# A change to a kernel

A Trainium2 kernel in raw Bass. Each change is traced through the code before it is run; then its result is given, and at the end why.

## The inputs

From the reference program:

~~~python
D_MODEL = 1024
BATCH = 1
SEQ = 512
DEPTH = 1
D_MIX = D_MODEL
ATTN_HEAD_DIM = 64
ATTN_HEADS = (D_MIX // 2) // ATTN_HEAD_DIM
ATTN_KV_HEADS = 2
ATTN_WIDTH = ATTN_HEADS * ATTN_HEAD_DIM
ATTN_KV_WIDTH = ATTN_KV_HEADS * ATTN_HEAD_DIM
WINDOW = 128
BLOCK = 128
ROPE_THETA = 10000.0
GLA_HEADS = 4
GLA_WIDTH = D_MIX - ATTN_WIDTH
GLA_DV = GLA_WIDTH // GLA_HEADS
GLA_DK = GLA_DV // 2
GLA_QK_WIDTH = GLA_HEADS * GLA_DK
GLA_GATE_RANK = 16
GLA_GATE_TAU = 16.0
GLA_CHUNK = 64
D_FF = 2816
PLE_DIM = 256
EPS = 1e-6
IN_SIZES = (ATTN_WIDTH, ATTN_KV_WIDTH, ATTN_KV_WIDTH,
            GLA_QK_WIDTH, GLA_QK_WIDTH, GLA_WIDTH, GLA_GATE_RANK, GLA_WIDTH)
D_IN = sum(IN_SIZES)
DEPTH_2 = 2
CHUNK = 64
Q_BLOCK = 128
ROPE_THETA_2 = 500000.0
ROPE_FRACTION = 4
NORM_EPS = 1e-6
N_MIXERS = 2
DIFF_HEAD_DIM = 64
DIFF_HEADS = D_MODEL // (2 * DIFF_HEAD_DIM)
DIFF_V_DIM = 2 * DIFF_HEAD_DIM
DSA_HEAD_DIM = 64
DSA_HEADS = D_MODEL // DSA_HEAD_DIM
DSA_Q_RANK = D_MODEL // 4
def setup_inputs(seed=0):
    out = dict(first_inputs(seed))
    for name, value in second_inputs(seed + 1).items():
        if name != "x":
            out[name + "_2"] = value
    return out
def setup_inputs(seed=0):
    import zlib
    import numpy as np
    out = dict(_drawn_inputs(seed))
    spreads = {}
    factors = {'q_norm': 7.131,
     'k_norm': 6.378,
     'attn_sinks': 7.237,
     'gla_b_gate': 2.745,
     'ple_gate_norm': 4.716,
     'norm_mix_2': 2.681,
     'norm_mlp_2': 2.733,
     'diff_q_norm_2': 5.074,
     'diff_k_norm_2': 5.011,
     'diff_lam_k1_2': 6.801,
     'diff_subln_2': 4.07,
     'dsa_cq_norm_2': 7.723,
     'dsa_q_norm_2': 8.0,
     'dsa_k_norm_2': 8.0}
    for name, (base, spread) in spreads.items():
        noise = np.random.default_rng([zlib.crc32(name.encode()), seed]).standard_normal(out[name].shape)
        drawn = base * np.exp(spread * noise) if base else spread * noise
        out[name] = __import__('jax').numpy.asarray(drawn.astype(out[name].dtype))
    for name, factor in factors.items():
        out[name] = (out[name] * factor).astype(out[name].dtype)
    return out
~~~

## The kernel

This version passes the check below. Parts that the changes do not touch are left out, as marked.

~~~python
from contextlib import ExitStack
import math
import numpy as np
import concourse.bass as bass
from concourse import mybir
F32 = mybir.dt.float32
F32R = mybir.dt.float32r
BF16 = mybir.dt.bfloat16
I32 = mybir.dt.int32
U8 = mybir.dt.uint8
ALU = mybir.AluOpType
ACT = mybir.ActivationFunctionType
AX = mybir.AxisListType
P = 128
D = 1024
S = 512
KT = D // P
NT = S // P
BC = 256
EPS = 1e-6
BIG = 1e30
HD = 64
# ... lines 23 to 31 left out
PAIR_UNITS = [(g, n) for g in range(KT) for n in (3, 1, 2, 0)]
G_FFN1, G_MIX, G_FFN2, G_PLEG, G_PLE, G_MIX0, G_MLP0, G_MIX1, G_MLP1 = range(0, 72, 8)
G_QN, G_KN, G_GLA, G_DQ, G_DK, G_SUB, G_SQ, G_SK, G_CQ, G_BG, G_LQ, G_LK, G_SINK = (
    72, 73, 74, 75, 76, 77, 78, 79, 80, 82, 84, 85, 86)
G_ROWS = 87
# ... lines 37 to 41 left out
    sel = np.zeros((P, 2 * KT + 2, 16), np.float32)
# ... lines 43 to 47 left out
    spread = np.zeros((P, KT * P), np.float32)
# ... lines 49 to 53 left out
        for rot, half in ((rot1, 32), (rot2, 8)):
# ... lines 55 to 63 left out
    qi, kj = p[:, None], np.arange(2 * P)[None]
    rel = kj - P - qi
    band = np.where((rel <= 0) & (rel > -P), 0, -BIG).astype(np.float32)
    first = np.where(kj < P, -BIG, band).astype(np.float32)
# ... lines 68 to 79 left out
    at, n = {}, 0
# ... lines 81 to 98 left out
def program(nc, io, out):
    at = plan()
    NB = at["end"]
    ctx = ExitStack()
    with ctx:
# ... lines 104 to 106 left out
        def sem(name):
            if name not in sems:
                sems[name] = ctx.enter_context(nc.semaphore(name))
            return sems[name]
# ... lines 111 to 117 left out
        KB = KT * S * 4
# ... lines 119 to 127 left out
        xg2_hi, xg2_lo, h2_hi, h2_lo, free_x2, free_h2 = h_hi, h_lo, xg_hi, xg_lo, free_h, free_x
        level = alias("level", [P, 8, P], U8, 2 * KB + 14 * S * 4)
        wgu = alias("wgu", [16, 256], F32, 2 * KB + 15 * S * 4)
        rstd = alias("rstd", [P, S], F32, 4 * KB)
        rstd_tok = sb("rstd_tok", [P, NT])
        buf_a = sb("buf_a", [P, 2, S])
        buf_b = sb("buf_b", [P, 2, S])
        buf_c = sb("buf_c", [P, 2, S])
        buf_d = sb("buf_d", [P, 2, S])
        ssq = alias("ssq", [P, S], F32, 4 * KB + S * 4)
        sq = alias("sq", [P, 2, S], F32, 4 * KB + 2 * S * 4)
        rs_hi = [alias(f"rs_hi{i}", [P, S], F32R, 4 * KB + (1 - i) * S * 4) for i in range(2)]
        rs_lo = [alias(f"rs_lo{i}", [P, S], F32R, 4 * KB + (2 + i) * S * 4) for i in range(2)]
        cos_t = sb("cos_t", [P, S])
        sin_t = sb("sin_t", [P, S])
        arena_at = nc.sbuf_base() if callable(nc.sbuf_base) else nc.sbuf_base
        arena = sb("arena", [P, 10752])
        p_hi = nc.alloc_sbuf_tensor_at("p_hi", [P, 2, S], F32R, offset=arena_at + 9728 * 4)
        p_lo = nc.alloc_sbuf_tensor_at("p_lo", [P, 2, S], F32R, offset=arena_at)
        gains = sb("gains", [P, G_ROWS])
        gcol = sb("gcol", [P, 8])
        ident = sb("ident", [P, P])
        ident_bf = sb("ident_bf", [P, P], BF16)
        sel = sb("sel", [P, 2 * KT + 2, 16])
        spread = sb("spread", [P, KT * P], F32R)
        rot = sb("rot", [P, 2, P])
        inv = sb("inv", [P, 2])
        mask_bf = sb("mask_bf", [P, 5 * P], BF16)
        mean = sb("mean", [P, P])
        eps = sb("eps", [P, 1])
        one = sb("one", [P, 1])
# ... lines 159 to 166 stand in the diff
                return sem("pairs" + kind), v + (per if name == "a3" else 0)
            users = (NORM if kind in ("_sq", "_msq", "_bc", "_nrm", "_rms", "_rs") else
                     ROPE if kind in ("_rot", "_sin", "_cos") else
                     SPLIT if kind == "_hi" else ("gla",) if kind == "_pre" else tuple(TILES))
            each = (lambda n: 1) if kind in ("_rms", "_rs") else TILES.get
            return sem("norm" + kind), v + sum(each(n) for n in users[:users.index(name)])
        def rows(w, k0, nk):
            return w[P * k0:P * (k0 + nk), :].rearrange("(k p) f -> p k f", p=P)
        def wait_lo(e, c, j=0):
            e.wait_ge(sem("lo_done"), 2 * j + (c + 1))
        def load(e, c, j, src, nk=KT, cols=BC):
            if c >= 2 or not isinstance(j, int):
                e.wait_ge(sem("lo_done"), 2 * j + (c - 1))
            dst = w_raw[:, c % 2, :].rearrange("p (k f) -> p k f", f=BC)[:, 0:nk, 0:cols]
            e.dma_start(dst, src).then_inc(sem(f"landed{c % 2}"), 16)
# ... lines 182 to 186 left out
        def hi(e, c, j=0):
            if c >= NB:
                return
            e.wait_ge(sem(f"landed{c % 2}"), 16 * j + 16 * (c // 2 + 1))
            if c >= 2:
                e.wait_ge(sem("pe_blk"), 2 * j + (c - 1))
            n = used(c)
            e.activation(w_hi[:, c % 2, 0:n], w_raw[:, c % 2, 0:n], ACT.Copy).then_inc(sem("hi_done"), 1)
        def lo(e, c, j=0):
            if c >= NB:
                return
            e.wait_ge(sem("hi_done"), 2 * j + (c + 1))
            n = used(c)
            e.tensor_tensor(w_lo[:, c % 2, 0:n], w_raw[:, c % 2, 0:n], w_hi[:, c % 2, 0:n].bitcast(F32),
                            ALU.subtract).then_inc(sem("lo_done"), 1)
        def two(c, m):
# ... lines 203 to 208 stand in the diff
            tok = io["x"].rearrange("a (n p) d -> p (a n) d", p=P)
            xin = arena[:, 0:4096].rearrange("p (n d) -> p n d", n=NT)
            stack = buf_d[:, 0, 0:P]
# ... lines 212 to 278 left out
                    sp.wait_ge(sem("pe_blk"), at["mix"])
                    sp.dma_start(wgu[:], io["gla_w_gate_up"][0]).then_inc(sem("mix_const"), 16)
                    sp.dma_start(free_h[:, 12:14, :].rearrange("p a c -> p (a c)"), io["c_level"]).then_inc(sem("mix_const"), 16)
            def plain(name, w, nblocks, nk=KT, off=0, first=0):
                c, v = at[name] + off, rows(w, 0, nk)
                for i in range(first, nblocks):
                    load(sp, c + i, 0, v[:, :, i * BC:(i + 1) * BC], nk=nk)
            plain("wout1", io["w_out"][0], 2)
            kk, kswap = arena[:, 2048:2560], arena[:, 2560:3072]
# ... lines 288 to 291 left out
            sp.wait_ge(sem("pe_blk"), at["wout1"] + 1)
            sp.dma_start(arena[:, 0:1024].rearrange("p (n d) -> p n d", n=NT),
                         io["p"].rearrange("l a (n p) d -> p (l a n) d", p=P)).then_inc(sem("p_in"), 16)
            sp.dma_start(arena[0:1, 1024:1536].bitcast(I32), io["positions_2"]).then_inc(sem("p_in"), 16)
            def load_proj():
                c = at["proj"]
                sp.wait_ge(sem("lo_done"), c - 1)
                sp.dma_start(w_raw[:, c % 2, :].rearrange("p (k f) -> p k f", k=2),
# ... lines 300 to 306 stand in the diff
            uq, uqi = rows(io["dsa_w_uq_2"][0], 0, 2), rows(io["dsa_w_uq_idx_2"][0], 0, 2)
            k0, v0 = 256, 1280
            ki = arena[:, 10240:10752]
            dsa_blocks = ([(v, 0, 256, KT), (v, 2304, 72, KT), (v, k0, BC, KT), (v, k0 + BC, BC, KT), (uqi, 0, BC, 2),
                           (uqi, BC, BC, 2), (v, k0 + 2 * BC, BC, KT), (v, k0 + 3 * BC, BC, KT)]
                          + [(uq, i * BC, BC, 2) for i in range(4)] + [(v, v0 + i * BC, BC, KT) for i in range(4)])
# ... lines 313 to 326 left out
        rs16 = [ssq[0:16, :], rstd[0:16, :]]
# ... lines 328 to 331 left out
        gq = arena[:, 3584:4608].rearrange("p (k t) -> p k t", t=S)
# ... lines 333 to 339 left out
        k2 = arena[:, 0:4096].rearrange("p (k t) -> p k t", t=S)
        v2 = arena[:, 4096:8192].rearrange("p (n f) -> p n f", n=NT)
        q2 = free_h2[:, 0:KT, :]
        qi = arena[:, 8192:10240].rearrange("p (k t) -> p k t", t=S)
        ki = arena[:, 10240:10752]
        cq_hi, cq_lo = h2_lo[:, 0:2, :], h2_lo[:, 2:4, :]
        cq = free_h2[:, 12:14, :]
# ... lines 347 to 354 left out
        kl = [buf_b[:, :, :], free_x[:, 12:14, :]]
        dl = [buf_c[:, :, :], buf_d[:, :, :]]
        band_mask, first_mask, chunk_mask = mask_bf[:, 0:256], mask_bf[:, 256:512], mask_bf[:, 512:640]
        widx = sm[:, 32:64].rearrange("p (n h) -> p n h", n=NT)
        sinks = sm[:, 88:96]
        top8 = sm[:, 80:88]
# ... lines 361 to 379 stand in the diff
        @block.tensor
        def _(pe):
            def mm(out, lhsT, rhs, start=True, stop=True):
                return pe.matmul(out, lhsT, rhs, start=start, stop=stop)
            def mm3(out, w, a, first, last):
                mm(out, w[0], a[0], first, False)
                mm(out, w[0], a[1], False, False)
                return mm(out, w[1], a[0], False, last)
# ... lines 388 to 390 left out
                    pe.wait_ge(sem("evac"), 2 * j + (c - 1))
            def wtile(c, k, m, width=P):
                at0 = k * BC + m * P
                return w_hi[:, c % 2, at0:at0 + width], w_lo[:, c % 2, at0:at0 + width]
# ... lines 395 to 402 left out
                        last.then_inc(sem("pe_blk"), 1)
# ... lines 404 to 412 left out
                        last.then_inc(sem("pe_blk"), 1)
                    if after:
                        after(t)
            def tok_blk(c, after=None, a=(xg_hi, xg_lo)):
                begin(c)
                tok_part(c, 0, BC, 2, after, a)
            def xg_waits(p):
                return {k: [(sem("xg_done"), 8 * p + k + 1)] for k in range(KT)}
            def stats(p):
                pe.wait_ge(sem("ssq_done"), 7 * (p + 1))
                last = mm(bank[4], mean[:], ssq[:])
                if p in (1, 4, 6):
                    for t in range(NT):
                        last = mm(bank[5][:, t:t + 1], ssq[:, t * P:(t + 1) * P], mean[:, 0:1])
                last.then_inc(sem("ms"), 1)
# ... lines 428 to 449 left out
            def gn_stats(name, part=None):
                d = GN[name]
                for i in part or range(len(d["tiles"])):
                    z, o, grp, idx, g = d["tiles"][i]
                    pe.wait_ge(*use(name, "_sq", i + 1))
                    mm(bank[4 + grp][0:16, :], sel[:, d["sel"] * KT + idx, :], sq[:, i % 2, :], idx == 0,
                       idx == d["sizes"][grp] - 1).then_inc(use(name, "_msq")[0], 1)
# ... lines 457 to 462 left out
                z, o, grp, idx, g = GN[name]["tiles"][i]
# ... lines 464 to 471 left out
            def gn_apply(name, rope, first=0):
                for i in range(first, len(GN[name]["tiles"])):
                    gn_step(name, rope, i)
                if rope is not None:
                    rotate(name, rope, len(GN[name]["tiles"]) - 1)
# ... lines 477 to 510 left out
            pe.wait_ge(sem("evac"), c + 4)
# ... lines 512 to 520 left out
            pe.wait_ge(sem("evac"), c + 10)
# ... lines 522 to 606 left out
            def wout(name, p, waits):
                for i in range(4):
                    blk(at[name] + i, a=hidden(p), waits=waits if i == 0 else {})
# ... lines 610 to 616 left out
            def embed(g):
                if g == 0:
# ... lines 619 to 621 left out
                    for t in range(KT):
# ... lines 623 to 628 left out
                        last.then_inc(sem("proj_mm"), 1) if t < KT - 1 else last.then_inc(sem("pe_blk"), 1)
                else:
                    pe.wait_ge(sem("emb_ssq"), 7)
                    mm(bank[5], mean[:], emb_sum).then_inc(sem("emb_ms"), 1)
                    pe.wait_ge(sem("pos_f32"), 1)
                    mm(bank[7], mean[0:1, :], pos_row).then_inc(sem("pos_mm"), 1)
            ffn("ffn2", GROUPS1, 2, True, between=embed, before_down=p_transpose)
            blk(at["gate"], waits=xg_waits(3))
# ... lines 637 to 652 stand in the diff
                    g, n = units[u]
                    w = (n + 1) * P
                    if u >= 2:
                        pe.wait_ge(*use(name, "_exp", u - 1))
                    for cc in range(2):
                        hs = slice(HD * cc, HD * cc + HD)
                        mm(bank[2 * (u % 2) + cc][:, 0:w], q2[hs, g, n * P:(n + 1) * P], k2[hs, g, 0:w], True, False)
                    for cc in range(2):
                        dst = bank[2 * (u % 2) + cc]
# ... lines 662 to 683 left out
                def values(u):
# ... lines 685 to 688 left out
                    for J in range(n + 1):
                        for cc in range(2 if dsa else 1):
                            if dsa:
                                dst = bank[6 + g % 2][HD * cc:HD * cc + HD, n * P:(n + 1) * P]
                                v = v2[:, J, (2 * g + cc) * HD:(2 * g + cc + 1) * HD]
                            else:
                                dst, v = bank[6 + g % 2][:, n * P:(n + 1) * P], v2[:, J, g * P:(g + 1) * P]
                            last = mm(dst, v, free_x2[:, 8 + 2 * (u % 2) + cc, J * P:(J + 1) * P], J == 0, J == n)
                    last.then_inc(use(name, "_pv")[0], 1)
                scores(0)
                scores(1)
                for u in range(len(units)):
                    if u + 2 < len(units):
                        scores(u + 2)
                    transposes(u)
# ... lines 704 to 715 stand in the diff
                if i >= 2:
                    pe.wait_ge(*use("qi", "_sin", i - 1))
                else:
                    pe.wait_ge(*use("kx", "_out", 1))
                    pe.wait_ge(sem("evac"), c + 6)
                mm(bank[4 + i % 2], rot[:, 1, :], qi[:, i, :]).then_inc(use("qi", "_rot")[0], 1)
# ... lines 722 to 737 left out
            pe.wait_ge(sem("evac"), c + 2)
# ... lines 739 to 779 left out
            pe.wait_ge(sem("evac"), NB)
# ... lines 781 to 789 left out
        def _(act):
            def a(out_, in_, f, **kw):
                return act.activation(out_, in_, f, **kw)
# ... lines 793 to 797 left out
            def stats(p):
                act.wait_ge(sem("ms"), p + 1)
                last = a(rstd[:], bank[4], ACT.Sqrt, bias=eps[:])
                if p in (1, 4, 6):
                    last = a(rstd_tok[:], bank[5][:, 0:NT], ACT.Sqrt, bias=eps[:])
                last.then_inc(sem("rms"), 1)
# ... lines 804 to 812 left out
                            act.wait_ge(sem("evac"), 2 * j + (c + 1))
# ... lines 814 to 829 left out
                            act.wait_ge(sem("evac"), c + i + 1)
# ... lines 831 to 835 left out
            def gn_squares(name, part):
                for i in part:
                    if i >= 2:
                        act.wait_ge(*use(name, "_msq", i - 1))
                    a(sq[:, i % 2, :], GN[name]["tiles"][i][0], ACT.Square).then_inc(use(name, "_sq")[0], 1)
            def gn_stats(name):
                gn_squares(name, range(len(GN[name]["tiles"])))
                gn_rms(name)
            def gn_rms(name):
                d = GN[name]
                act.wait_ge(*use(name, "_msq", len(d["tiles"])))
                for grp in range(len(d["sizes"])):
                    last = a(rs16[grp], bank[4 + grp][0:16, :], ACT.Sqrt, bias=eps[0:16, :])
                last.then_inc(use(name, "_rms")[0], 1)
            def gn_split(name, dst, src, ready):
                for i, (z, o, grp, idx, g) in enumerate(GN[name]["tiles"]):
                    act.wait_ge(*use(name, ready, i + 1))
                    a(dst[:, o, :], src[:, i % 2, :], ACT.Copy).then_inc(use(name, "_hi")[0], 1)
# ... lines 854 to 876 left out
                    act.wait_ge(sem("evac"), c + i + 1)
# ... lines 878 to 886 left out
                act.wait_ge(sem("evac"), c + 9 + m)
# ... lines 888 to 941 left out
            def wout(name, p):
                c = at[name]
                for i in range(4):
                    act.wait_ge(sem("evac"), c + i + 1)
                    fin(p, 2 * i)
                    fin(p, 2 * i + 1)
                    hi(act, c + 2 + i)
# ... lines 949 to 960 left out
                            act.wait_ge(sem("pe_blk"), c + 1)
# ... lines 962 to 974 left out
            for i in range(4):
                act.wait_ge(sem("evac"), c + i + 1)
                a(sig[:, 2 * i:2 * i + 2, :], buf_a[:], ACT.Sigmoid).then_inc(sem("sig"), 1)
                hi(act, c + 2 + i)
# ... lines 979 to 993 stand in the diff
                    w, so = (units[u][1] + 1) * P, 8 * (u % 4)
                    act.wait_ge(*use(name, "_m", u + 1))
                    if u >= 3:
                        act.wait_ge(*use(name, "_t", u - 2))
                    for cc in range(2):
                        last = a(free_x2[:, 2 * (u % 3) + cc, 0:w], bank[2 * (u % 2) + cc][:, 0:w], ACT.Exp,
                                 bias=sm[:, so + cc:so + cc + 1], accum_out=sm[:, so + 2 + cc:so + 3 + cc])
                    last.then_inc(use(name, "_exp")[0], 1)
# ... lines 1002 to 1011 left out
                def out_tile(g):
# ... lines 1013 to 1015 left out
                    else:
                        a(q2[:, g, :], bank[6 + g % 2], ACT.Copy).then_inc(use(name, "_oc")[0], 1)
                exp(0)
                exp(1)
                for u, (g, n) in enumerate(units):
                    ptc(u)
                    if u + 2 < len(units):
                        exp(u + 2)
# ... lines 1024 to 1033 stand in the diff
            stats(6)
            def relus(n):
                for hh in range(8):
# ... lines 1037 to 1044 left out
                    act.wait_ge(sem("evac"), c + 1)
# ... lines 1046 to 1056 left out
                    act.wait_ge(sem("evac"), c + 8)
# ... lines 1058 to 1061 left out
                    act.wait_ge(sem("evac"), c + 9)
                    gn_squares("sq", range(6, 10))
                if i == 10:
                    act.wait_ge(sem("evac"), c + 10)
                    gn_squares("sq", range(10, 12))
                    act.wait_ge(sem("evac"), c + 11)
                    gn_squares("sq", range(12, 14))
                if i == 11:
                    act.wait_ge(sem("evac"), c + 12)
# ... lines 1071 to 1084 left out
        def _(dve):
            chain = [0]
            def link(ins):
                chain[0] += 1
                ins.then_inc(sem("dve_chain"), 1)
                dve.wait_ge(sem("dve_chain"), chain[0])
            def tt(o, x, y, op):
                return dve.tensor_tensor(o, x, y, op)
            def stt(o, x, s_, y, op0, op1):
                return dve.scalar_tensor_tensor(out=o, in0=x, scalar=s_, in1=y, op0=op0, op1=op1)
            def ts(o, x, s1, s2, op0, op1=None):
                if op1 is None:
                    return dve.tensor_scalar(o, x, s1, None, op0)
                return dve.tensor_scalar(o, x, s1, s2, op0, op1)
# ... lines 1099 to 1101 left out
                    ALU.mult, ALU.subtract).then_inc(sem("xg_done"), 1)
            def stats(p):
                dve.wait_ge(sem("rms"), p + 1)
                link(dve.reciprocal(rstd[:], rstd[:]))
                if p in (1, 4, 6):
                    link(dve.reciprocal(rstd_tok[:], rstd_tok[:]))
            def evac_scaled(c, dst, j=0, ms=(0, 1)):
                dve.wait_ge(sem("pe_blk"), 2 * j + (c + 1))
                for m in ms:
                    last = tt(dst[:, m, :], two(c, m), rstd[:], ALU.mult)
                last.then_inc(sem("evac"), 1)
            def evac_tok(c, dst, f0):
                dve.wait_ge(sem("pe_blk"), c + 1)
                for t in range(NT):
                    last = ts(dst[:, t, f0:f0 + BC], two(c, t // 2)[:, (t % 2) * BC:(t % 2 + 1) * BC],
                              rstd_tok[:, t:t + 1], None, ALU.mult)
                last.then_inc(sem("evac"), 1)
            def residual(c, i, scale, p_next):
                dve.wait_ge(sem("pe_blk"), c + i + 1)
# ... lines 1121 to 1123 left out
                last.then_inc(sem("evac"), 1)
# ... lines 1125 to 1141 left out
                            dve.wait_ge(sem("evac"), 2 * j + (c + 2))
# ... lines 1143 to 1152 left out
                                dve.wait_ge(sem("evac"), 2 * j + (c + s_ + 1))
# ... lines 1154 to 1166 left out
            def gn_rsqrt(name):
                dve.wait_ge(*use(name, "_rms", 1))
                for grp in range(len(GN[name]["sizes"])):
                    link(dve.memset(sq[:, grp, :], 0.0))
                    link(dve.reciprocal(sq[0:16, grp, :], rs16[grp]))
                    link(dve.tensor_copy(rs_hi[grp][:], sq[:, grp, :]))
                    last = tt(rs_lo[grp][:], sq[:, grp, :], rs_hi[grp][:].bitcast(F32), ALU.subtract)
                last.then_inc(use(name, "_rs")[0], 1)
            def gn_scale(name, i):
                z, o, grp, idx, g = GN[name]["tiles"][i]
# ... lines 1177 to 1195 left out
                tiles = GN[name]["tiles"]
# ... lines 1197 to 1207 left out
                for i, (z, o, grp, idx, g) in enumerate(GN[name]["tiles"]):
# ... lines 1209 to 1276 left out
            dve.wait_ge(sem("pe_blk"), c + 3)
# ... lines 1278 to 1280 left out
            last.then_inc(sem("evac"), 1)
            lo(dve, c + 4)
            dve.wait_ge(sem("pe_blk"), c + 4)
            tt(glr, two(c + 3, 0)[0:16, :], rstd[0:16, :], ALU.mult).then_inc(sem("evac"), 1)
# ... lines 1285 to 1422 left out
            for i in range(4):
# ... lines 1424 to 1426 left out
                link(tt(ei, ei, si, ALU.mult))
                for t in (2 * i, 2 * i + 1):
                    tt(x_res[:, t, :], x_res[:, t, :], emb[:, t, :], ALU.add).then_inc(sem("ple_x"), 1)
# ... lines 1430 to 1449 stand in the diff
                    w, so = (units[u][1] + 1) * P, 8 * (u % 4)
                    dve.wait_ge(*use(name, "_s", u + 1))
                    dve.tensor_reduce(sm[:, so:so + 2], psum[:, 2 * (u % 2):2 * (u % 2) + 2, 0:w], AX.X, ALU.max,
                                      negate=True).then_inc(use(name, "_m")[0], 1)
                def norm(u):
                    w, so = (units[u][1] + 1) * P, 8 * (u % 4)
                    dve.wait_ge(*use(name, "_exp", u + 1))
                    link(dve.reciprocal(sm[:, so + 4:so + 6], sm[:, so + 2:so + 4]))
                    p0, p1 = (free_x2[:, 2 * (u % 3) + cc, 0:w] for cc in range(2))
# ... lines 1459 to 1473 left out
                for u, (g, n) in enumerate(units):
                    norm(u)
                    if u + 2 < len(units):
                        smax(u + 2)
                    if dsa and u % NT == 1 and g >= 1:
# ... lines 1479 to 1486 stand in the diff
            c = at["dsa"]
            stats(6)
            def evac_copy(c, dst):
                dve.wait_ge(sem("pe_blk"), c + 1)
                for m in range(2):
                    last = dve.tensor_copy(dst[:, m, :], two(c, m))
                last.then_inc(sem("evac"), 1)
# ... lines 1494 to 1579 left out
        def _(pool):
            def add_squares(ready, done, r0, d0, dst):
                for t in range(1, KT):
                    pool.wait_ge(sem(ready), r0 + t + 1)
                    if t == 1:
                        ins = pool.tensor_tensor(dst, sq[:, 0, :], sq[:, 1, :], ALU.add)
                    else:
                        pool.wait_ge(sem(done), d0 + t - 1)
                        ins = pool.tensor_tensor(dst, dst, sq[:, t % 2, :], ALU.add)
# ... lines 1589 to 1602 left out
                    pool.tensor_tensor(GN["sq"]["tiles"][i][1], buf_b[:, i % 2, :], buf_c[:, i % 2, :],
                                       ALU.add).then_inc(use("sq", "_out")[0], 1)
# ... lines 1605 to 1613 left out
            def gn_cos(name):
                rope_cos(name, [buf_a[:, i % 2, :] for i in range(len(GN[name]["tiles"]))], "_nrm")
# ... lines 1616 to 1627 left out
            gla_q(8, dl[1], ql[1], part=slice(256, 512), e=10, s_=6)
            gla_q(9, dl[0], dl[0], part=slice(384, 512), e=11)
            fin(2)
            add_squares("emb_sq", "emb_ssq", 0, 0, emb_sum)
# ... lines 1632 to 1638 stand in the diff
            pool.wait_ge(*use("kx", "_out", 1))
            pool.wait_ge(sem("evac"), at["dsa"] + 6)
            rope_cos("qi", [qi[:, i, :] for i in range(4)], None)
# ... lines 1642 to 1653 left out
    arrays, io = {}, {}
# ... lines 1655 to 1657 left out
        io[name] = nc.dram_tensor("in_" + name, a.shape, mybir.dt.from_np(a.dtype), kind="ExternalInput").ap()
# ... lines 1659 to 1662 left out
~~~

## The check

Each version is built for the chip and then run in the instruction-level simulator with its race detector on. The run must end, and the outputs must be finite and agree with the reference within bounds. A version can fail by a data race, a semaphore race, a deadlock, NaN or inf, wrong values, a read of memory that it has not written, or a refusal by the build. The simulator fills memory that was never written with NaN and refuses most reads of bytes that still belong to an earlier tile.

## Change 1, to the kernel above

~~~diff
--- before.py
+++ after.py
@@ -159,8 +159,8 @@
         sm = sb("sm", [P, 96])
         psum = ctx.enter_context(nc.psum_tensor("psum", [P, 8, S], F32))
         bank = [psum[:, i, :] for i in range(8)]
-        TILES = {"gq": 5, "gla": 4, "dq": 16, "sub": 8, "cq": 2, "kx": 1, "qi": 4, "sq": 16}
-        ROPE, SPLIT, NORM = ("gq", "dq", "kx", "qi", "sq"), ("gla", "sub", "cq"), tuple(t for t in TILES if t != "qi")
+        TILES = {"gq": 5, "gla": 4, "cq": 2, "kx": 1, "qi": 4, "sq": 16}
+        ROPE, SPLIT, NORM = ("gq", "kx", "qi", "sq"), ("gla", "cq"), tuple(t for t in TILES if t != "qi")
         def use(name, kind, v=0):
             if name in ("a2", "a3"):
                 per = {"_oc": KT, "_hi": 0}.get(kind, KT * NT)
@@ -203,6 +203,8 @@
             return bank[2 * (c % 2) + m]
         def emb_bank(t):
             return two(at["proj"], t % 2) if t % 4 < 2 else bank[4 + t % 4]
+        DC = at["diff"]
+        DB, NB0 = 2 * (DC % 2), 2 * ((DC + 1) % 2)
         block = ctx.enter_context(nc.Block())
         @block.sync
         def _(sp):
@@ -300,7 +302,9 @@
                              rows(io["ple_w_proj"][0], 0, 2)).then_inc(sem(f"landed{c % 2}"), 16)
             ffn("ffn2", GROUPS1, io["ffn2_w_gate"][0], io["ffn2_w_up"][0], io["ffn2_w_down"][0], between=load_proj)
             plain("gate", io["ple_w_gate"][0], 4)
-            plain("diff", io["diff_w_in_2"][0], 12)
+            for b in range(12):
+                f0 = D * (b % 3) + BC * (b // 3)
+                load(sp, DC + b, 0, rows(io["diff_w_in_2"][0], 0, KT)[:, :, f0:f0 + BC])
             plain("wout2", io["diff_w_out_2"][0], 4)
             ffn("mlp0", GROUPS2, None, io["mlp_w1_2"][0], io["mlp_w2_2"][0])
             c, v = at["dsa"], rows(io["dsa_w_in_2"][0], 0, KT)
@@ -361,19 +365,40 @@
         GN = {
             "gq": dict(tiles=[(aq[:, t, :], aq[:, t, :], 0, t, gcol[:, 0:1]) for t in range(4)]
                        + [(ak, ak, 0, 4, gains[:, G_KN:G_KN + 1])], sel=0, sizes=[5]),
-            "dq": dict(tiles=[(q2[:, t, :], q2[:, t, :], 0, t, gcol[:, 1:2]) for t in range(KT)]
-                       + [(k2[:, t, :], k2[:, t, :], 1, t, gains[:, G_DK:G_DK + 1]) for t in range(KT)], sel=0, sizes=[8, 8]),
             "kx": dict(tiles=[(kw, ki, 0, 0, None)], sel=0, sizes=[1]),
             "sq": dict(tiles=[(k2[:, t, :], k2[:, t, :], 1, t, gains[:, G_SK:G_SK + 1]) for t in range(KT)]
                        + [(q2[:, t, :], q2[:, t, :], 0, t, gcol[:, 2:3]) for t in range(KT)], sel=0, sizes=[8, 8]),
             "gla": dict(tiles=[(gla_o[:, t, :], 4 + t, 0, t, gains[:, G_GLA:G_GLA + 1]) for t in range(4)], sel=1, sizes=[4]),
-            "sub": dict(tiles=[(q2[:, t, :], t, 0, t, gcol[:, 3:4]) for t in range(KT)], sel=1, sizes=[8]),
             "cq": dict(tiles=[(cq[:, t, :], t, 0, t, gains[:, G_CQ + t:G_CQ + t + 1]) for t in range(2)], sel=2, sizes=[2]),
         }
         def xg(p):
             return (xg_hi, xg_lo) if p < 4 else (xg2_hi, xg2_lo)
         def hidden(p):
             return (h_hi, h_lo) if p < 4 else (h2_hi, h2_lo)
+        UNIT0 = 54
+        p_buf = arena[:, 8192:10240].rearrange("p (b c t) -> p b c t", b=2, c=2)
+        pt_buf = [arena[:, 10240:10752], buf_d[:, 0, :]]
+        STEP_N = [4, 4, 6, 6, 2, 2]
+        def n_before(j):
+            return sum(STEP_N[:j])
+        def step_tile(j, x):
+            if x >= 4:
+                return q2[:, 2 * (j - 2) + x - 4, :], gcol[:, 3:4]
+            t = 2 * j + x // 2
+            return (k2[:, t, :], gains[:, G_DK:G_DK + 1]) if x % 2 else (q2[:, t, :], gcol[:, 1:2])
+        def step_xs(j):
+            return range(4, 6) if j >= 4 else range(STEP_N[j])
+        def n_at(j, x):
+            return n_before(j) + (x - 4 if j >= 4 else x)
+        SQ_AT = {9: 0, 17: 2, 20: 4, 21: 5, 25: 1, 33: 3}
+        STAT_AT = {11: 0, 19: 2, 22: 4, 23: 5, 27: 1, 35: 3}
+        SQ_ORDER = [(j, x) for j in range(4) for x in (0, 2, 4, 5, 1, 3) if x < STEP_N[j]] + [(j, x) for j in (4, 5) for x in (4, 5)]
+        def stat_bank(j):
+            return bank[NB0 + 1] if j < 4 else bank[DB + 1] if j == 4 else bank[4]
+        def spread_bank(j):
+            return bank[NB0] if j < 4 else bank[DB] if j == 4 else bank[5]
+        def score_base(u):
+            return NB0 if u >= 24 and u % 2 == 0 else 4
         def ngain(p, t):
             g = NORM_GAIN[p] + t
             return gains[:, g:g + 1]
@@ -637,16 +662,134 @@
             stats(3)
             for i in range(1, 4):
                 blk(at["gate"] + i)
-            c = at["diff"]
-            blk(c, a=xg(4), waits=xg_waits(4))
-            stats(4)
-            for i in range(1, 8):
-                blk(c + i, a=xg(4))
-                gn_stats("dq", (2 * i - 2, 2 * i - 1))
-            tok_blk(c + 8, after=lambda t: gn_stats("dq", (14, 15)) if t == 0 else None, a=xg(4))
-            for i in range(3):
-                tok_blk(c + 9 + i, after=lambda t: gn_step("dq", 1, 4 * i + t), a=xg(4))
-            gn_apply("dq", 1, first=12)
+            def diff_dense(slot):
+                b, m, k = slot // 16, slot % 16 // 8, slot % 8
+                if k == 0 and m == 0:
+                    wait_lo(pe, DC + b)
+                    if b:
+                        pe.wait_ge(sem("diff_ev0"), b)
+                    else:
+                        pe.wait_ge(sem("evac"), DC - 1)
+                elif k == 0 and b:
+                    pe.wait_ge(sem("evac"), DC + b)
+                if b == 0 and m == 0:
+                    pe.wait_ge(sem("xg_done"), 8 * 4 + k + 1)
+                dst = bank[DB + m]
+                if b % 3 < 2:
+                    last = mm3(dst, wtile(DC + b, k, m), (xg2_hi[:, k, :], xg2_lo[:, k, :]), k == 0, k == KT - 1)
+                else:
+                    t = 2 * m + k // 4
+                    ts = slice(t * P, (t + 1) * P)
+                    for kk in range(2 * (k % 4), 2 * (k % 4) + 2):
+                        last = mm3(dst[:, (t % 2) * BC:(t % 2 + 1) * BC], (xg2_hi[:, kk, ts], xg2_lo[:, kk, ts]),
+                                   wtile(DC + b, kk, 0, BC), kk == 0, kk == KT - 1)
+                if k == KT - 1:
+                    last.then_inc(sem("pe_blk") if m else sem("diff_h0"), 1)
+            def step_stat(j, x):
+                pe.wait_ge(sem("dn_sq"), SQ_ORDER.index((j, x)) + 1)
+                xs = [y for y in (0, 2, 4, 5, 1, 3) if y in step_xs(j)]
+                if x == xs[0]:
+                    if j == 0:
+                        pe.wait_ge(sem("evac"), DC)
+                    elif j < 4:
+                        pe.wait_ge(sem("dq_sin"), 4 * j)
+                    elif j == 5:
+                        pe.wait_ge(use("a2", "_exp")[0], 32)
+                mm(stat_bank(j)[0:16, :], sel[:, (KT if x >= 4 else 0) + x, :], sq[:, SQ_ORDER.index((j, x)) % 2, :],
+                   x == xs[0], x == xs[-1]).then_inc(sem("dn_msq"), 1)
+            def step_spread(j, x):
+                pe.wait_ge(sem("dn_rs"), j + 1)
+                n = n_at(j, x)
+                if n:
+                    pe.wait_ge(sem("dn_nrm"), n)
+                mm(spread_bank(j), spread[:, x * P:(x + 1) * P], rs_hi[0][:], True, False)
+                mm(spread_bank(j), spread[:, x * P:(x + 1) * P], rs_lo[0][:], False, True).then_inc(sem("dn_bc"), 1)
+            def step_rotate(j, x):
+                i, n = 4 * j + x, n_at(j, x)
+                pe.wait_ge(sem("dn_nrm"), n + 1)
+                if i:
+                    pe.wait_ge(sem("dq_sin"), i)
+                mm(bank[NB0 + 1], rot[:, 1, :], buf_a[:, n % 2, :]).then_inc(sem("dq_rot"), 1)
+            def diff_scores(u):
+                g, n = PAIR_UNITS[u]
+                w = (n + 1) * P
+                if u % 8 == 0:
+                    pe.wait_ge(sem("dq_out"), 4 * (u // 8 + 1))
+                if u == 24:
+                    pe.wait_ge(sem("dn_nrm"), n_before(4))
+                elif u:
+                    pe.wait_ge(*use("a2", "_exp", u if u < 24 else u - 1))
+                at0 = score_base(u)
+                for cc in range(2):
+                    hs = slice(HD * cc, HD * cc + HD)
+                    mm(bank[at0 + cc][:, 0:w], q2[hs, g, n * P:(n + 1) * P], k2[hs, g, 0:w], True, False)
+                for cc in range(2):
+                    last = mm(bank[at0 + cc][:, n * P:w], ident_bf[:], chunk_mask, False, True)
+                last.then_inc(use("a2", "_s")[0], 1)
+            def diff_transposes(u):
+                g, n = PAIR_UNITS[u]
+                pe.wait_ge(*use("a2", "_prob", u + 1))
+                if u:
+                    pe.wait_ge(*use("a2", "_ptc", u))
+                for J in range(n + 1):
+                    last = pe.transpose(bank[6][:, J * P:(J + 1) * P], p_buf[:, u % 2, 0, J * P:(J + 1) * P], ident[:])
+                last.then_inc(use("a2", "_t")[0], 1)
+            def diff_values(u):
+                g, n = PAIR_UNITS[u]
+                pe.wait_ge(*use("a2", "_ptc", u + 1))
+                if u % 8 == 0:
+                    pe.wait_ge(sem("evac"), DC + 3 * (u // 8 + 1))
+                if u % NT == 0 and g:
+                    pe.wait_ge(*use("a2", "_oc", g))
+                for J in range(n + 1):
+                    last = mm(bank[7][:, n * P:(n + 1) * P], v2[:, J, g * P:(g + 1) * P],
+                              pt_buf[u % 2][:, J * P:(J + 1) * P], J == 0, J == n)
+                last.then_inc(use("a2", "_pv")[0], 1)
+            for slot in range(192):
+                diff_dense(slot)
+                j, y = divmod(slot, 48)
+                if slot == 7:
+                    stats(4)
+                if y in STAT_AT and STAT_AT[y] < STEP_N[j]:
+                    step_stat(j, STAT_AT[y])
+                j, y = divmod(slot - 41, 48)
+                if j >= 0 and y % 2 == 0 and y // 2 < STEP_N[j]:
+                    step_spread(j, y // 2)
+                j, y = divmod(slot - 44, 48)
+                if j >= 0 and y % 2 == 0 and y // 2 < 4:
+                    step_rotate(j, y // 2)
+                u, phase = divmod(slot - UNIT0, 6)
+                if u >= 0 and phase == 0:
+                    diff_scores(u)
+                if u >= 1 and phase == 2:
+                    diff_transposes(u - 1)
+                if u >= 1 and phase == 4:
+                    diff_values(u - 1)
+            step_rotate(3, 2)
+            diff_scores(23)
+            step_spread(3, 4)
+            step_rotate(3, 3)
+            diff_transposes(22)
+            step_spread(3, 5)
+            diff_values(22)
+            diff_scores(24)
+            diff_transposes(23)
+            diff_scores(25)
+            diff_values(23)
+            for u in range(24, 32):
+                if u + 2 < 32:
+                    diff_scores(u + 2)
+                diff_transposes(u)
+                if u > 24:
+                    diff_values(u - 1)
+                if u == 26:
+                    step_stat(4, 4)
+                    step_stat(4, 5)
+                if u == 28:
+                    step_spread(4, 4)
+                if u == 29:
+                    step_spread(4, 5)
+            diff_values(31)
             def pairs_attention(name, dsa):
                 units = PAIR_UNITS
                 def scores(u):
@@ -704,12 +847,19 @@
                     if u >= 1:
                         values(u - 1)
                 values(len(units) - 1)
-            pe.wait_ge(sem("evac"), c + 12)
-            pe.wait_ge(*use("dq", "_out", 16))
-            pairs_attention("a2", False)
-            gn_stats("sub")
-            gn_apply("sub", None)
-            wout("wout2", 5, {k: [use("sub", "_out", k + 1)] for k in range(KT)})
+            def last_outputs(k):
+                if k == 1:
+                    step_stat(5, 4)
+                    step_stat(5, 5)
+                if k >= 4 and k < 6:
+                    step_spread(5, k)
+            c = at["wout2"]
+            pe.wait_ge(sem("evac"), c)
+            pe.wait_ge(sem("dn_nrm"), n_before(5))
+            blk(c, a=hidden(5), waits={k: [(sem("sub_out"), k + 1)] for k in range(KT)}, after=last_outputs)
+            pe.wait_ge(use("a2", "_exp")[0], 32)
+            for i in range(1, 4):
+                blk(c + i, a=hidden(5))
             ffn("mlp0", GROUPS2, 5, False)
             c = at["dsa"]
             def qi_rotate(i):
@@ -979,15 +1129,98 @@
                 for t in (2 * i, 2 * i + 1):
                     act.wait_ge(sem("ple_x"), t + 1)
                     fin(4, t)
-            c = at["diff"]
+            def step_square(j, x):
+                z = SQ_ORDER.index((j, x))
+                if j < 4 and x < 4:
+                    b = 3 * j + x % 2
+                    if x // 2 == 0:
+                        act.wait_ge(sem("diff_ev0"), b + 1)
+                    else:
+                        act.wait_ge(sem("evac"), DC + b + 1)
+                elif x == 4:
+                    act.wait_ge(*use("a2", "_oc", 2 * (j - 2) + 1))
+                else:
+                    act.wait_ge(*use("a2", "_oc", 2 * (j - 2) + 2))
+                if z >= 2:
+                    act.wait_ge(sem("dn_msq"), z - 1)
+                if j and z % 2 == 0:
+                    act.wait_ge(sem("dn_bc"), n_before(j))
+                a(sq[:, z % 2, :], step_tile(j, x)[0], ACT.Square).then_inc(sem("dn_sq"), 1)
+            def step_rms(j):
+                act.wait_ge(sem("dn_msq"), n_before(j + 1))
+                if j:
+                    act.wait_ge(sem("dn_bc"), n_before(j))
+                a(rs16[0], stat_bank(j)[0:16, :], ACT.Sqrt, bias=eps[0:16, :]).then_inc(sem("dn_rms"), 1)
+            def sub_hi(j, x):
+                n, o = n_at(j, x), 2 * (j - 2) + x - 4
+                act.wait_ge(sem("dn_nrm"), n + 1)
+                a(h2_hi[:, o, :], buf_a[:, n % 2, :], ACT.Copy).then_inc(sem("sub_hi"), 1)
+            def diff_exp(u):
+                w, so = (PAIR_UNITS[u][1] + 1) * P, 8 * (u % 4)
+                act.wait_ge(*use("a2", "_m", u + 1))
+                if u >= 2:
+                    act.wait_ge(*use("a2", "_t", u - 1))
+                for cc in range(2):
+                    last = a(p_buf[:, u % 2, cc, 0:w], bank[score_base(u) + cc][:, 0:w], ACT.Exp,
+                             bias=sm[:, so + cc:so + cc + 1], accum_out=sm[:, so + 2 + cc:so + 3 + cc])
+                last.then_inc(use("a2", "_exp")[0], 1)
+            def diff_ptc(u):
+                w = (PAIR_UNITS[u][1] + 1) * P
+                act.wait_ge(*use("a2", "_t", u + 1))
+                if u >= 2:
+                    act.wait_ge(*use("a2", "_pv", u - 1))
+                a(pt_buf[u % 2][:, 0:w], bank[6][:, 0:w], ACT.Copy).then_inc(use("a2", "_ptc")[0], 1)
+            def diff_out(g):
+                act.wait_ge(*use("a2", "_pv", 4 * (g + 1)))
+                a(q2[:, g, :], bank[7], ACT.Copy).then_inc(use("a2", "_oc")[0], 1)
             stats(4)
-            for i in range(12):
-                hi(act, c + 2 + i)
-                if i < 8:
-                    act.wait_ge(sem("evac"), c + i + 1)
-                    gn_squares("dq", (2 * i, 2 * i + 1))
-                if i == 7:
-                    gn_rms("dq")
+            for slot in range(193):
+                if slot % 16 == 0 and slot:
+                    hi(act, DC + slot // 16 + 1)
+                j, y = divmod(slot, 48)
+                if j < 4 and y in SQ_AT and SQ_AT[y] < STEP_N[j]:
+                    step_square(j, SQ_AT[y])
+                if j < 4 and y == 36:
+                    step_rms(j)
+                j, y = divmod(slot - 44, 48)
+                if j >= 0 and y in (8, 10) and STEP_N[j] == 6:
+                    sub_hi(j, y // 2)
+                u, phase = divmod(slot - UNIT0, 6)
+                if u >= 0 and phase == 2:
+                    diff_exp(u)
+                if u >= 1 and phase == 3:
+                    diff_ptc(u - 1)
+                if u >= 1 and phase == 5 and u % NT == 0:
+                    diff_out(u // NT - 1)
+            diff_exp(23)
+            diff_ptc(22)
+            sub_hi(3, 4)
+            sub_hi(3, 5)
+            diff_exp(24)
+            diff_ptc(23)
+            diff_exp(25)
+            diff_out(5)
+            for u in range(24, 32):
+                diff_ptc(u)
+                if u + 2 < 32:
+                    diff_exp(u + 2)
+                if u == 25:
+                    step_square(4, 4)
+                    step_square(4, 5)
+                if u == 27:
+                    step_rms(4)
+                if u == 28:
+                    diff_out(6)
+                if u == 29:
+                    sub_hi(4, 4)
+                if u == 30:
+                    sub_hi(4, 5)
+            step_square(5, 4)
+            diff_out(7)
+            step_square(5, 5)
+            step_rms(5)
+            sub_hi(5, 4)
+            sub_hi(5, 5)
             def pairs_attention(name, dsa):
                 units = PAIR_UNITS
                 def exp(u):
@@ -1024,10 +1257,6 @@
                     if u % NT == 1 and g >= 1:
                         out_tile(g - 1)
                 out_tile(KT - 1)
-            pairs_attention("a2", False)
-            act.wait_ge(*use("a2", "_oc", 8))
-            gn_stats("sub")
-            gn_split("sub", h2_hi, buf_a, "_nrm")
             wout("wout2", 5)
             ffn("mlp0", GROUPS2, 5, False, 6)
             c = at["dsa"]
@@ -1430,20 +1659,109 @@
                 lo(dve, c + 2 + i)
                 for t in (2 * i, 2 * i + 1):
                     fin(4, t)
-            c = at["diff"]
+            def diff_evac(b, m):
+                if m:
+                    dve.wait_ge(sem("pe_blk"), DC + b + 1)
+                else:
+                    dve.wait_ge(sem("diff_h0"), b + 1)
+                i, t = b // 3, 2 * (b // 3) + m
+                if b % 3 < 2:
+                    last = tt((k2 if b % 3 else q2)[:, t, :], bank[DB + m], rstd[:], ALU.mult)
+                else:
+                    for t in range(2 * m, 2 * m + 2):
+                        last = ts(v2[:, t, i * BC:(i + 1) * BC], bank[DB + m][:, (t % 2) * BC:(t % 2 + 1) * BC],
+                                  rstd_tok[:, t:t + 1], None, ALU.mult)
+                last.then_inc(sem("evac") if m else sem("diff_ev0"), 1)
+            def step_rsqrt(j):
+                dve.wait_ge(sem("dn_rms"), j + 1)
+                link(dve.memset(sq[:, 0, :], 0.0))
+                link(dve.reciprocal(sq[0:16, 0, :], rs16[0]))
+                link(dve.tensor_copy(rs_hi[0][:], sq[:, 0, :]))
+                tt(rs_lo[0][:], sq[:, 0, :], rs_hi[0][:].bitcast(F32), ALU.subtract).then_inc(sem("dn_rs"), 1)
+            def step_scale(j, x):
+                n, (z, g) = n_at(j, x), step_tile(j, x)
+                dve.wait_ge(sem("dn_bc"), n + 1)
+                if 2 <= x < 4:
+                    dve.wait_ge(sem("dq_cos"), 4 * j + x - 1)
+                elif j and j < 4 and x < 2:
+                    dve.wait_ge(sem("dq_cos"), 4 * j)
+                    dve.wait_ge(sem("dq_sin"), 4 * j)
+                elif x >= 4:
+                    dve.wait_ge(sem("dq_cos"), min(16, 4 * j + 4))
+                stt(buf_a[:, n % 2, :], spread_bank(j), g, z, ALU.mult, ALU.mult).then_inc(sem("dn_nrm"), 1)
+            def step_finish(j, x):
+                if x < 4:
+                    i = 4 * j + x
+                    dve.wait_ge(sem("dq_rot"), i + 1)
+                    if i >= 2:
+                        dve.wait_ge(sem("dq_out"), i - 1)
+                    tt(buf_b[:, i % 2, :], bank[NB0 + 1], sin_t[:], ALU.mult).then_inc(sem("dq_sin"), 1)
+                else:
+                    n, o = n_at(j, x), 2 * (j - 2) + x - 4
+                    dve.wait_ge(sem("sub_hi"), o + 1)
+                    tt(h2_lo[:, o, :], buf_a[:, n % 2, :], h2_hi[:, o, :].bitcast(F32), ALU.subtract).then_inc(sem("sub_out"), 1)
+            def diff_max(u):
+                w, so = (PAIR_UNITS[u][1] + 1) * P, 8 * (u % 4)
+                dve.wait_ge(*use("a2", "_s", u + 1))
+                dve.tensor_reduce(sm[:, so:so + 2], psum[:, score_base(u):score_base(u) + 2, 0:w], AX.X, ALU.max,
+                                  negate=True).then_inc(use("a2", "_m")[0], 1)
+            def diff_norm(u):
+                w, so = (PAIR_UNITS[u][1] + 1) * P, 8 * (u % 4)
+                dve.wait_ge(*use("a2", "_exp", u + 1))
+                p0, p1 = p_buf[:, u % 2, 0, 0:w], p_buf[:, u % 2, 1, 0:w]
+                link(dve.reciprocal(sm[:, so + 4:so + 6], sm[:, so + 2:so + 4]))
+                ts(p0, p0, sm[:, so + 4:so + 5], None, ALU.mult)
+                link(tt(sm[:, so + 5:so + 6], sm[:, so + 5:so + 6], gcol[:, 4:5], ALU.mult))
+                stt(p0, p1, sm[:, so + 5:so + 6], p0, ALU.mult, ALU.add).then_inc(use("a2", "_prob")[0], 1)
             stats(4)
-            for i in range(4):
-                evac_scaled(c + i, q2[:, 2 * i:2 * i + 2, :])
-                lo(dve, c + 2 + i)
-            for i in range(4):
-                evac_scaled(c + 4 + i, k2[:, 2 * i:2 * i + 2, :])
-                lo(dve, c + 6 + i)
-            gn_rsqrt("dq")
             dve.wait_ge(sem("tables"), 2)
-            for i in range(4):
-                evac_tok(c + 8 + i, v2, i * BC)
-                lo(dve, c + 10 + i)
-                gn_rope("dq", part=range(4 * i, 4 * i + 4))
+            for slot in range(193):
+                if slot % 8 == 0 and slot:
+                    b, m = divmod(slot // 8 - 1, 2)
+                    diff_evac(b, m)
+                    if m:
+                        lo(dve, DC + b + 2)
+                j, y = divmod(slot - 38, 48)
+                if j >= 0 and y == 0:
+                    step_rsqrt(j)
+                j, y = divmod(slot - 46, 48)
+                if j >= 0 and y % 2 == 0 and y // 2 < STEP_N[j]:
+                    step_finish(j, y // 2)
+                j, y = divmod(slot - 42, 48)
+                if j >= 0 and y % 2 == 0 and y // 2 < STEP_N[j]:
+                    step_scale(j, y // 2)
+                u, phase = divmod(slot - UNIT0, 6)
+                if u >= 0 and phase == 1:
+                    diff_max(u)
+                if u >= 0 and phase == 5:
+                    diff_norm(u)
+            diff_max(23)
+            step_finish(3, 2)
+            step_scale(3, 4)
+            step_finish(3, 3)
+            step_scale(3, 5)
+            diff_norm(23)
+            diff_max(24)
+            step_finish(3, 4)
+            step_finish(3, 5)
+            diff_max(25)
+            for u in range(24, 32):
+                diff_norm(u)
+                if u + 2 < 32:
+                    diff_max(u + 2)
+                if u == 28:
+                    step_rsqrt(4)
+                if u == 29:
+                    step_scale(4, 4)
+                    step_finish(4, 4)
+                if u == 30:
+                    step_scale(4, 5)
+                    step_finish(4, 5)
+            step_rsqrt(5)
+            step_scale(5, 4)
+            step_finish(5, 4)
+            step_scale(5, 5)
+            step_finish(5, 5)
             def pairs_attention(name, dsa):
                 units = PAIR_UNITS
                 def smax(u):
@@ -1479,8 +1797,6 @@
                         out_tile(g - 1)
                 if dsa:
                     out_tile(KT - 1)
-            pairs_attention("a2", False)
-            gn_split("sub", h2_hi, h2_lo)
             for i in range(4):
                 residual(at["wout2"], i, 1.0, 5)
             ffn("mlp0", GROUPS2, 5, False, 1.0, 6)
@@ -1632,7 +1948,21 @@
             fin(3)
             fin(4)
             pool.wait_ge(sem("tables"), 2)
-            gn_cos("dq")
+            def dq_add(i):
+                pool.wait_ge(sem("dq_sin"), i + 1)
+                pool.wait_ge(sem("dq_cos"), i + 1)
+                t = 2 * (i // 4) + i % 4 // 2
+                pool.tensor_tensor((k2 if i % 2 else q2)[:, t, :], buf_b[:, i % 2, :], buf_c[:, i % 2, :],
+                                   ALU.add).then_inc(sem("dq_out"), 1)
+            for i in range(16):
+                n = n_before(i // 4) + i % 4
+                pool.wait_ge(sem("dn_nrm"), n + 1)
+                if i >= 2:
+                    pool.wait_ge(sem("dq_out"), i - 1)
+                pool.tensor_tensor(buf_c[:, i % 2, :], buf_a[:, n % 2, :], cos_t[:], ALU.mult).then_inc(sem("dq_cos"), 1)
+                if i:
+                    dq_add(i - 1)
+            dq_add(15)
             fin(5)
             fin(6)
             gn_cos("kx")
~~~

### Trace

1. Hunks in order.
 - `TILES`, `ROPE`, `SPLIT`, `NORM` drop "dq" and "sub".
 - `DB` and `NB0` name two PSUM bank pairs.
 - SP loads the 12 diff blocks as q, k, v for each pair of heads.
 - `GN` loses two entries. New helpers add `p_buf` (arena 8192 to 10240), `pt_buf` (arena 10240 to 10752 and `buf_d[:,0]`), `STEP_N` and bank choosers.
 - PE gets a 192-slot schedule of dense work, norm steps and attention units, then a tail. `wout2` block 0 carries step 5.
 - ACT, DVE and Pool get matching schedules with semaphores `dn_*`, `dq_*`, `diff_h0`, `diff_ev0`, `sub_*`.

2. Counts. `n_before` gives 0, 4, 8, 14, 20, 22, with total 24. The printed "dq" and "sub" calls go together with their `TILES` entries, so `use` offsets shrink on both sides. The "a3" offset assumes 32 increments per pair kind, but 8 for `_oc` and 0 for `_hi`. The new code gives 32 of `_s`, `_m`, `_exp`, `_prob`, `_t`, `_ptc`, `_pv`, and 8 of `_oc`.

3. Weights. Block b loads columns `D*(b%3)+BC*(b//3)`: b=0 is q 0..255, b=4 is k 256.., b=11 is v 768... `diff_evac` sends b%3 of 0 or 1 to `q2` or `k2` tile 2*(b//3)+m, and v to `v2[:, t, i*BC:]`. These agree. ACT `hi` runs for DC+2 (slot 16) to DC+13 (slot 192), and DVE `lo` for the same blocks. `wout` resumes at DC+14, so none is missed.

4. Are the dense banks protected, since all blocks use `DB`? At b=0 PE waits `evac >= DC-1`, which frees gate block DC-2, the same parity. At b>0, m=0 waits `diff_ev0 >= b`, and m=1 waits `evac >= DC+b`. Each bank has been read before rewriting. In a v block two 256-column groups share a bank; the second group's start clears bits, not data, after the first has finished, as the Trainium skill's PSUM page states. No loss.

5. `NB0+1` serves both statistics and rotation. Does a rotation fall inside a statistic group? Step j statistics occupy slots 48j+11 to 48j+35; rotations of j-1 are at 48j-4 to 48j+2. The first statistic waits `dq_sin >= 4*j`, and j=0 waits `evac >= DC`. Rotation follows `dn_nrm`, itself after `dn_rms`. Separate.

6. Aliases: `rs_hi[0]` is `ssq`, `rs_lo[0]` is `sq[:,0]`, while `rs_hi[1]` is `rstd`. Dense evacuation needs `rstd` throughout. Each step uses only group 0, so `rstd` survives. A square into `sq[:,0]` has even z and waits `dn_bc >= n_before(j)`; `step_rms` waits the same before rewriting `ssq`. `step_rsqrt` follows `dn_rms`, hence all `dn_msq`. The old `ssq` reader, `stats(4)`, is at slot 7, before the first statistic at 11.

7. `buf_a[n%2]`: who still reads n-2? For x=2,3, `dq_cos >= 4j+x-1` covers Pool, and `step_finish(j,x-2)`, issued earlier in the same slot, waited on the rotation. For x>=4 all four cosines are awaited, and the matching finish precedes. After sub tiles, x=0,1 follow `step_finish(j-1,4..5)`, which waited `sub_hi`. In the tail the order finish(3,2), scale(3,4), finish(3,3), scale(3,5) holds this too.

8. Rope output. Pool issues cos(i), then add(i-1). `buf_c` reuse waits `dq_out >= i-1`; `buf_b` reuse does too. Scores for u=0, 8, 16, 24 wait `dq_out` 4, 8, 12, 16. They are at slots 54, 102, 150 and the tail; step j's last finish is at 48j+52, so DVE reaches it first.

9. Attention buffers. exp(u) overwrites `p_buf[u%2]` after `_t >= u-1`, so transpose u-2 is done and norm u-2 earlier. ptc(u) waits `_pv >= u-1`. Bank 6 is guarded by `_ptc >= u`; bank 7 on a new g by `_oc >= g`. Scores below 24 use banks 4,5 after exp(u-1). S24 goes to `NB0` after `dn_nrm >= 20` and `dq_out >= 16`, freeing spread and rotation. S25 waits `_exp >= 24`, S26 `_exp >= 25`, each being the last user of its pair.

10. In `diff_norm`, does the final `stt` read a stale `p0`? The `ts` is followed by a linked `tt` on the FIFO engine, then the `stt`: an intervening op plus a completion wait. The Trainium skill's VectorE page names either as removing the stale read.

11. Does `q2` still serve when overwritten in place? `diff_out(g)` waits `_pv >= 4*(g+1)`, past every score of g. `sub_hi` writes `h2_hi[:, o]` after `dn_nrm` for that tile, so square and scale have read it. `h2_lo` is filled after `sub_hi`. The gate blocks' readers of that region precede `diff_h0` on PE.

12. Deadlock, middle trip. At slot 116 ACT squares (2,4) needing `_oc` 1; `diff_out(0)` and `(1)` were at 83 and 107. DVE scale(2,4) at slot 146 needs `dq_cos` 12; Pool's cos(11) needs add(9), hence finish(2,1) at 144. All point backwards.

13. Tail. PE rotate(3,2) needs scale(3,2) at 190 and finish(3,1) at 192, both issued before DVE stops at max(23). S23 follows, freeing max(23). spread(3,5) needs scale(3,4), whose cos 16 needs only earlier work. S24 needs scale(3,5), before norm(23). ACT ptc(22) precedes the sub_hi pair, so V22 proceeds.

14. Last units. Statistics of step 4 use `DB+1` at u=26, after V24 (at u=25) waited `evac >= DC+12`. rms(4) is at ACT u=27, rsqrt(4) at DVE u=28, spread at PE u=28 and 29. V28 needs `_oc` 7, issued by ACT at u=28 after V27. No ring.

15. `wout2`. Block 0 waits `dn_nrm >= 22`, so bank `DB` is read out; later blocks wait `_exp >= 32` before `NB0`. Step 5 uses banks 4,5, its first statistic also after `_exp >= 32`. Spreads come at k=4,5, before waits for `sub_out` 7 and 8 at k=6,7. `blk`'s body, with its `after` argument and whether that runs once per k, is left out; nothing printed contradicts it.

16. New memory. `p_buf` is read only over `0:w`, written by exp. `sm` reaches column 30, below `widx` at 32. Rows left unselected in steps 4 and 5 are zero from `sel`, giving a finite sqrt(eps).

17. Weighing: no printed line leaves an access unordered. The riskiest new access is S24 into `NB0`, closed by the `dn_nrm` 20 and `dq_out` 16 waits. The unseen `blk` hook is the remaining doubt. The forecast is a pass.

Verdict before the run: it passes the check (chance of passing: 82 in 100).

### Result

The version deadlocked.

~~~text
DeadlockException: Deadlock detected!
simulate(): machine quiescent with 56 timeline(s) still parked — deadlock:
  core 0 I-10531: parked on SemWait { wait: SyncWait { sync_type: semaphore, id: 212, ant_name: Some("pairs_m"), wait_mode: sem_ge_imm, wait_value: Some(1), wait_reg: None }, receive_overhead_ns: 8 }
  core 0 I-12920: parked on SemWait { wait: SyncWait { sync_type: semaphore, id: 168, ant_name: Some("pairs_s"), wait_mode: sem_ge_imm, wait_value: Some(1), wait_reg: None }, receive_overhead_ns: 7 }
[cut]
~~~

## Trying a fix

The cut message prints two waits, both at count 1: `pairs_m`, ACT's `diff_exp(0)`, and `pairs_s`, DVE's `diff_max(0)` at slot 55. Both need PE's `diff_scores(0)` at slot 54, which waits for `dq_out` 4. That count comes from `dq_add(3)`. The Pool loop issues it only in iteration 4, behind `cos(4)`, whose wait is `dn_nrm` 5 from `step_scale(1, 0)`. DVE reaches that at slot 90, behind `diff_max(0)`, so the ring closes. The added lines `if i:` and `dq_add(i - 1)` set it off; `dq_add(7)` and `dq_add(11)` have the same delay. A repair that keeps the slots must finish each step's fourth addition without the next step's norm. Reordering Pool does this and keeps the readiness wait of `diff_scores`, which its reads of `q2` and `k2` need.

~~~diff
--- before.py
+++ after.py
@@ -1961,7 +1961,8 @@
                     pool.wait_ge(sem("dq_out"), i - 1)
                 pool.tensor_tensor(buf_c[:, i % 2, :], buf_a[:, n % 2, :], cos_t[:], ALU.mult).then_inc(sem("dq_cos"), 1)
-                if i:
+                if i % 4:
                     dq_add(i - 1)
-            dq_add(15)
+                if i % 4 == 3:
+                    dq_add(i)
             fin(5)
             fin(6)
~~~

Additions 3, 7, 11 and 15 now follow their own step's cosine. Their sine products are issued at slots 52, 100 and 148 and in the tail, ahead of the scores that need them. The additions still number sixteen in order, so `buf_b` and `buf_c` keep their guards. Later waits, recounted through the tail, point backwards. The doubt left is a fault hidden behind slot 54, most likely in the unprinted `after` handling of `blk`; a pass is more likely. Chance of passing: 79 in 100.

The patched version passed the check.

The run confirms that no wait ring is left and that the outputs agree; the patched version was not run on a chip. The patch cures the fault: Pool really issues the fourth addition of steps 0, 1 and 2 before it waits for the next step's norm; `dq_add(15)` keeps its place. It gives up only the order that put the next step's first cosine ahead of that addition, and no part of the change. The unprinted `after` handling of `blk`, the forecast's doubt, brought no failure.

## Why change 1 failed

The rule is in the code: each engine's stream waits in order. Before the change, `pe.wait_ge(*use("dq", "_out", 16))` stood after all the dense blocks and norm steps, so no norm step of "dq" was queued behind it on TensorE. A chip would hang too (not run); the Trainium skill's page on debugging hangs lists unsatisfiable semaphore waits as a cause.

The trace in hindsight. Step 8 went wrong. It wrote "Pool issues cos(i), then add(i-1)" and then closed the `dq_out` waits with "step j's last finish is at 48j+52, so DVE reaches it first". It assumed that the DVE finish was the last thing needed, and did not run Pool's own queue across the group boundary.

Comparing slot 89 for `step_spread(1, 0)` with slot 54 for `diff_scores(0)` would have shown it. Scores 8 and 16 have the same gap: slot 102 against the spread at 137, and 150 against 185. Only score 24 is spared, as `dq_add(15)` follows the loop.

Step 12's "All point backwards" holds for the waits that it lists, but does not clear the middle trip of a deadlock: it took Pool only for cos(11), and never asked what holds add(11). Step 16 is off by one: `sm` is written up to column 29, the slice ending at 30.

To carry over. When a schedule delays an engine's last output of a group behind the first wait of the next group, trace that engine's own queue across the boundary. Compare the slot that satisfies that wait with the slot where the consumer of the delayed output blocks.
